# A change to a kernel

A Trainium2 kernel in raw Bass. Each change is traced through the code before it is run; then its result is given, and at the end why.

## The inputs

From the reference program:

~~~python
D_MODEL = 1024
BATCH = 1
SEQ = 256
DEPTH = 1
DEC_BATCH = 1
DEC_SEQ = 1024
PAST_LEN = 128
N_META = 16
D_MIX = D_MODEL
D_POOL = D_MIX // 4
POOL_WINDOWS = (2, 4, 8, 16)
N_POOL_GROUPS = len(POOL_WINDOWS)
D_POOL_GROUP = D_POOL // N_POOL_GROUPS
D_MLSTM = D_MIX - D_POOL
N_HEADS = 4
HEAD_DIM = D_MLSTM // N_HEADS
CHUNK = 64
CONV_K = 3
N_GATE = 4 * N_HEADS
N_IN = D_POOL + 4 * D_MLSTM + N_GATE
N_EXPERTS = 16
CAPACITY_FACTOR = 2
D_FF = D_MODEL
EPS = 1e-6
NEG = -1e30
kernel_name = "hybrid_pool_mlstm_ec_encoder"
_drawn_inputs = setup_inputs
def setup_inputs(seed: int = 0) -> dict:
    key = jax.random.key(seed)
    ks = jax.random.split(key, 20)
    f32 = jnp.float32
    nrm = lambda k, s, sc: jax.random.normal(k, s, f32) * sc
    gate_base = jnp.array([0.0, 0.0, 3.0, 3.0], f32)[None, :, None]
    return {
        "x_prompt": nrm(ks[0], (BATCH, SEQ, D_MODEL), 1.0),
        "x_sample": nrm(ks[1], (DEC_BATCH, DEC_SEQ, D_MODEL), 1.0),
        "meta_tokens": nrm(ks[2], (N_META, D_MODEL), 1.0),
        "norm1_g": 1.0 + nrm(ks[3], (DEPTH, D_MODEL), 0.02),
        "w_in": nrm(ks[4], (DEPTH, D_MODEL, N_IN), D_MODEL ** -0.5),
        "conv_w": nrm(ks[5], (DEPTH, CONV_K, 2 * D_MLSTM), CONV_K ** -0.5),
        "conv_b": nrm(ks[6], (DEPTH, 2 * D_MLSTM), 0.01),
        "gate_b": gate_base + nrm(ks[7], (DEPTH, 4, N_HEADS), 0.3),
        "pool_w": nrm(ks[8], (DEPTH, N_POOL_GROUPS, D_POOL_GROUP, D_POOL_GROUP), D_POOL_GROUP ** -0.5),
        "pool_scale": 1.0 + nrm(ks[9], (DEPTH, D_POOL), 0.02),
        "mh_norm_g": 1.0 + nrm(ks[10], (DEPTH, D_MLSTM), 0.02),
        "w_out": nrm(ks[11], (DEPTH, D_MIX, D_MODEL), D_MIX ** -0.5),
        "norm2_g": 1.0 + nrm(ks[12], (DEPTH, D_MODEL), 0.02),
        "w_router": nrm(ks[13], (DEPTH, D_MODEL, N_EXPERTS), D_MODEL ** -0.5),
        "w_gate": nrm(ks[14], (DEPTH, N_EXPERTS, D_MODEL, D_FF), D_MODEL ** -0.5),
        "w_up": nrm(ks[15], (DEPTH, N_EXPERTS, D_MODEL, D_FF), D_MODEL ** -0.5),
        "w_down": nrm(ks[16], (DEPTH, N_EXPERTS, D_FF, D_MODEL), D_FF ** -0.5),
        "final_g": 1.0 + nrm(ks[17], (D_MODEL,), 0.02),
    }
def setup_inputs(seed=0):
    import zlib
    import numpy as np
    out = dict(_drawn_inputs(seed))
    spreads = {}
    factors = {'norm1_g': 3.059,
     'conv_b': 37.131,
     'pool_scale': 4.212,
     'mh_norm_g': 11.78,
     'norm2_g': 3.659,
     'final_g': 8.214}
    for name, (base, spread) in spreads.items():
        noise = np.random.default_rng([zlib.crc32(name.encode()), seed]).standard_normal(out[name].shape)
        drawn = base * np.exp(spread * noise) if base else spread * noise
        out[name] = __import__('jax').numpy.asarray(drawn.astype(out[name].dtype))
    for name, factor in factors.items():
        out[name] = (out[name] * factor).astype(out[name].dtype)
    return out
~~~

## The kernel

This version passes the check below. Parts that the changes do not touch are left out, as marked.

~~~python
import math
import numpy as np
import concourse.bass as bass
from concourse import mybir
from concourse.alu_op_type import AluOpType as ALU
from contextlib import ExitStack
F32 = mybir.dt.float32
BF16 = mybir.dt.bfloat16
U32 = mybir.dt.uint32
ACT = mybir.ActivationFunctionType
AX = mybir.AxisListType
P = 128
D = 1024
KT = D // P
N_META, PAD = 16, 48
SEQ_P, SEQ_S = 256, 1024
BOUND = PAD + N_META + SEQ_P
T = BOUND + PAD + N_META + SEQ_S
NT = T // P
BT = BOUND // P
REAL = ((PAD, BOUND), (BOUND + PAD, T))
D_POOL, D_ML = 256, 768
HD = 192
PAIR = 2 * HD
VW = HD + 1
# ... lines 26 to 29 left out
EPS = 1e-6
NEG = -1e30
LN_SCALE = math.log(HD ** -0.5)
CHUNKS = ((0, 512), (512, 1024), (1024, T))
BW = 32
# ... lines 35 to 41 stand in the diff
        o[name] = at
        at += n
    o["end"] = at
    return o
def bank_plan():
    keys = []
    for i in range(NT):
        keys += [("x", i, 0), ("x", i, 1)]
    keys += [("par",)]
    for i in range(NT + 1):
        if i < NT:
            keys.append(("g", i))
        if i:
            keys.append(("gt", i - 1))
# ... lines 56 to 69 stand in the diff
        if i == 0:
            keys += [("yT", 0, 0), ("yT", 0, 1)]
        if i < NT:
            keys += [("wo", i, 0), ("wo", i, 1)]
            if i + 1 < NT:
                keys += [("yT", i + 1, 0), ("yT", i + 1, 1)]
# ... lines 76 to 78 left out
    plan, used = {}, [0, 0, 0]
    for n, key in enumerate(keys):
        used[n % 3] += 1
        plan[key] = (n % 3, used[n % 3])
# ... lines 83 to 85 left out
        self.eng, self.sem, self.n = eng, sem, 0
    def do(self, ins):
        ins.then_inc(self.sem, 1)
        self.n += 1
        return self.n
    def settle(self):
        self.eng.wait_ge(self.sem, self.n)
def encoder_program(nc, x_prompt, x_sample, meta, g1, w_in, conv_w, conv_b, gate_b, pool_w, pool_scale,
                    mh_g, w_out, g2, w_router, w_gate, w_up, w_down, final_g, rcount, y_prompt, y_sample):
    plan, off = bank_plan(), layout()
# ... lines 96 to 99 left out
    with ctx:
        def sb(name, shape, dt=F32):
            return ctx.enter_context(nc.sbuf_tensor(name, shape, dt))
        def sem(name):
            return ctx.enter_context(nc.semaphore(name))
        arena = sb("arena", [P, off["end"]])
        def area(name, n, parts=P, shift=0):
            a = off[name] + shift if isinstance(name, str) else name + shift
            return arena[0:parts, a:a + n]
# ... lines 109 to 113 left out
        par = sb("par", [P, 56])
        small = sb("small", [P, 96])
# ... lines 116 to 119 left out
        ps = [ctx.enter_context(nc.psum_tensor(f"bank{b}", [P, 512], F32)) for b in range(8)]
        hT = area("hT", KT * T).rearrange("p (k t) -> p k t", k=KT)
        qT = area("qT", 3 * T).rearrange("p (j t) -> p j t", j=3)
        kT = area("kT", 3 * T).rearrange("p (j t) -> p j t", j=3)
        qkT = (qT, kT)
        q1h = area("q1h", T)
        og = area("og", NT * PAIR).rearrange("p (i h d) -> p i h d", i=NT, h=2)
        v = area("v", NT * 2 * VW).rearrange("p (i h d) -> p i h d", i=NT, h=2)
        Cb = area("Cb", NT * 3 * VW).rearrange("p (i j d) -> p i j d", i=NT, j=3)
        Cf = area("Cf", 3 * VW).rearrange("p (j d) -> p j d", j=3)
        Wb = [area("W", KT * PAIR, shift=s * KT * PAIR).rearrange("p (k n) -> p k n", k=KT) for s in range(2)]
        Z = area("Z", 1424)
        negM = area("negM", T, NR)
        E = area("E", 512)
        Pm = area("Pm", 512)
        inter = area("inter", 4 * VW).rearrange("p (q d) -> p q d", q=4)
        num = area("num", 4 * VW).rearrange("p (q d) -> p q d", q=4)
        kw = area("kw", 2 * PAIR).rearrange("p (s h d) -> p s h d", s=2, h=2)
        hh = area("hh", 2 * PAIR).rearrange("p (s h d) -> p s h d", s=2, h=2)
# ... lines 139 to 146 stand in the diff
        prow = area("E", P, 48)
# ... lines 148 to 155 stand in the diff
        wout_in = sem("wout_in")
# ... lines 157 to 163 stand in the diff
        params_in = sem("params_in")
        prow_in, gw_in, gb_in = sem("prow_in"), sem("gw_in"), sem("gb_in")
        pool_par_in, mhg_in = sem("pool_par_in"), sem("mhg_in")
        zeroed = sem("zeroed")
        ident_done = sem("ident_done")
        masks_done = sem("masks_done")
        w_slot_in = [sem("w_slot0_in"), sem("w_slot1_in")]
        act_step, dve_step, pool_step = sem("act_step"), sem("dve_step"), sem("pool_step")
        rows_dve = sem("rows_dve")
        rows_act = sem("rows_act")
        rows_ready = sem("rows_ready")
        mixed_ready = sem("mixed_ready")
        pw_ready = sem("pw_ready")
        ypool_out = sem("ypool_out")
        centre_tap = sem("centre_tap")
# ... lines 179 to 185 stand in the diff
        y_scaled, y_out = sem("y_scaled"), sem("y_out")
        x_rows = {0: [(PAD, meta[:, :]), (64, x_prompt[0, 0:64, :])],
                  1: [(0, x_prompt[0, 64:192, :])],
# ... lines 189 to 197 stand in the diff
            return direction * BW + head
        def multiplied(eng, key):
            b, k = plan[key]
            eng.wait_ge(full[b], k)
        def read_out(eng, key):
            b, k = plan[key]
            eng.wait_ge(free[b], k)
        state_key = [k for p in range(2) for k in
                     [("cb1", p, i) for i in range(NT - 1, 0, -1)] + [("cf1", p, i) for i in range(NT)]]
# ... lines 207 to 213 stand in the diff
            def _(sp):
                w_view = w_in[0].rearrange("(k p) n -> p k n", p=P)
                def load_w(n):
                    c, w = w_blocks[n]
                    if n >= 2:
# ... lines 219 to 234 stand in the diff
                    for n, (what, d) in enumerate(((0, 0), (0, 1), (1, 0), (1, 1))):
                        src = gw[:, :, (2 * what + d) * 4:(2 * what + d) * 4 + 4]
                        c = what * NR + d * BW
                        sp.dma_start(Wg[:, :, c:c + 4], src).then_inc(gw_in, 16)
                        sp.dma_start(gb[d * BW:d * BW + 4, what:what + 1],
# ... lines 240 to 249 stand in the diff
                    sp.dma_start(psc[:, j, :], pool_scale[0:1, j * P:(j + 1) * P].to_broadcast([P, P])).then_inc(pool_par_in, 16)
                sp.dma_start(mhg, mh_g[0:1, 0:PAIR].to_broadcast([P, PAIR])).then_inc(mhg_in, 16)
# ... lines 252 to 262 stand in the diff
                                lo, hi = 4 * g, min(4 * g + 4, NT)
                                sp.dma_start(y_d[lo * P:hi * P, j * P:(j + 1) * P].rearrange("(i p) n -> p i n", p=P),
                                             ypool[:, 0:(hi - lo) * P].rearrange("p (i n) -> p i n", n=P)).then_inc(ypool_out, 16)
                    if n == 6:
                        sp.wait_ge(og_ready, NT)
                        sp.dma_start(mhg, mh_g[0:1, PAIR:D_ML].to_broadcast([P, PAIR])).then_inc(mhg_in, 16)
# ... lines 269 to 275 stand in the diff
                             area("og", NT * PAIR).rearrange("p (i n) -> p i n", i=NT)).then_inc(y_out, 16)
                sp.wait_ge(y_out, 32)
                sp.wait_ge(ypool_out, 96)
            @block.gpsimd
            def _(pool):
# ... lines 281 to 298 left out
                pool.tensor_tensor(pw[:, :, :], pw[:, :, :], psc[:, :, :], ALU.mult).then_inc(pw_ready, 1)
# ... lines 300 to 318 left out
                for p in range(2):
                    for i in range(NT):
# ... lines 321 to 323 left out
                        pool.tensor_tensor(og[:, i, :, :], og[:, i, :, :],
                                           mhg.rearrange("p (h d) -> p h d", h=2), ALU.mult).then_inc(og_ready, 1)
                    for i in range(NT):
                        pool.wait_ge(hh_ready, p * NT + i + 1)
                        pool.wait_ge(og_ready, p * NT + i + 1)
                        pool.tensor_tensor(og[:, i, :, :], og[:, i, :, :], hh[:, i % 2, :, :], ALU.mult).then_inc(y_raw, 1)
# ... lines 330 to 332 left out
                    pool.tensor_tensor(ogf, ogf, ss_h[:, :].unsqueeze(2).to_broadcast([P, 2 * NT, HD]), ALU.mult).then_inc(y_scaled, 1)
            @block.scalar
            def _(act):
                st = Steps(act, act_step)
                def evac(key, out, src, func=ACT.Copy, **kw_):
                    b, k = plan[key]
# ... lines 339 to 353 stand in the diff
                evac(("par",), par[:, 0:48], lambda b: b[:, 0:48])
                for i in range(NT):
                    evac(("g", i), gtok[:, i, :], lambda b: b[:, 0:2 * NR])
                act.wait_ge(rows_dve, 1)
# ... lines 358 to 361 left out
                act.activation(R[2], R[2], ACT.Ln, bias=1.0).then_inc(rows_act, 1)
                for j in range(2):
                    if j:
                        act.wait_ge(mixed_ready, 1)
                    for c, (lo, hi) in enumerate(CHUNKS):
                        b, k = plan[("u", j, c)]
                        act.wait_ge(full[b], k)
                        if j == 0 and c == 0:
                            act.wait_ge(zeroed, 3)
                        act.activation(U[:, 8 + lo:8 + hi], ps[b][:, 0:hi - lo], ACT.Copy).then_inc(free[b], 1)
# ... lines 372 to 387 left out
                def conv_centre(p, w, j):
# ... lines 389 to 391 left out
                    if n == 3:
                        b, k = plan[("po", 1, 2)]
                        act.wait_ge(full[b], k)
                    for c, (lo, hi) in enumerate(CHUNKS):
                        b, k = plan[("qk", p, w, j, c)]
                        act.wait_ge(full[b], k)
                        if n == 0 and c == 0:
                            act.wait_ge(zeroed, 4)
                        act.activation(Z[:, 1 + lo:1 + hi], ps[b][:, 0:hi - lo], ACT.Copy).then_inc(free[b], 1)
                    act.wait_ge(free[b], k)
                    ct = w * 6 + p * 3 + j
                    act.activation(qkT[w][:, j, :], Z[:, 1:1 + T], ACT.Identity, scale=par[:, 12 + ct:13 + ct],
                                   bias=par[:, 36 + ct:37 + ct]).then_inc(centre_tap, 1)
                def silu(p, w, j):
                    n = (p * 2 + w) * 3 + j
                    act.wait_ge(taps_done, n + 1)
                    if w == 0 and j == 1:
# ... lines 409 to 412 left out
                        act.memzero(qT[64:P, 1, :]).then_inc(silu_done, 1)
                    else:
                        act.activation(qkT[w][:, j, :], qkT[w][:, j, :], ACT.Silu).then_inc(silu_done, 1)
                def weigh_keys(key, p, i, d, n):
                    b, k = plan[key]
                    act.wait_ge(full[b], k)
# ... lines 419 to 423 left out
                    last.then_inc(free[b], 1)
                def decays(p, i, n):
                    act.wait_ge(full[3], n + 1)
                    if n:
                        read_out(act, ("S", (n - 1) // NT, (n - 1) % NT))
                    for q, (d, h) in enumerate(ORDER):
                        r = row(d, 2 * p + h)
                        last = act.activation(E[:, q * P:(q + 1) * P], ps[3][:, q * P:(q + 1) * P], ACT.Exp,
                                              bias=cols[:, i, 3, r:r + 1])
                    last.then_inc(free[3], 1)
                def square_hh(p, i):
# ... lines 435 to 437 left out
                    for h in range(2):
                        act.wait_ge(hh_sq, 2 * (p * NT + i) + h) if p + i + h else None
                        act.activation(junk_h, hh[:, i % 2, h, :], ACT.Square, accum_out=ss_h[:, 2 * i + h:2 * i + h + 1]).then_inc(hh_sq, 1)
                for p in range(2):
                    for w in range(2):
                        for j in range(3):
                            conv_centre(p, w, j)
# ... lines 445 to 450 stand in the diff
                                act.wait_ge(full[b], k)
                                if n:
                                    act.wait_ge(ypool_out, 16 * n)
                                wd = 512 if n % 3 < 2 else (NT - 8) * P
                                act.activation(ypool[:, 0:wd], ps[b][:, 0:wd], ACT.Copy).then_inc(free[b], 1)
                    if p == 0:
                        for i in range(NT):
                            evac(("rc", i), cols[:, i, :, :], lambda b: b[:, 0:4 * NR].rearrange("p (a n) -> p a n", a=4))
                        evac(("sp",), spc[:, :, :], lambda b: b[:, 0:12 * NT].rearrange("p (a n) -> p a n", a=12))
                        b, k = plan[("sp",)]
                        act.wait_ge(free[b], k)
                    for i in range(NT):
                        b, k = plan[("vo", p, i, 0)]
# ... lines 464 to 473 stand in the diff
                        n += 1
                    decays(p, 0, p * NT)
                    for i in range(NT):
                        weigh_keys(("kf", p, i), p, i, 0, n)
                        n += 1
                        m = p * NT + i
                        for half in range(2):
                            act.wait_ge(full[4 + half], m + 1)
                            if m and half == 0:
                                act.wait_ge(free[7], m)
                            for hd in range(2):
                                q = 2 * half + hd
                                r = row(ORDER[q][0], 2 * p + hd)
                                last = act.activation(inter[:, q, :], ps[4 + half][:, hd * VW:(hd + 1) * VW], ACT.Copy,
                                                      scale=cols[:, i, 0, r:r + 1])
                            last.then_inc(free[4 + half], 1)
# ... lines 490 to 493 left out
                    square_hh(p, NT - 1)
                    act.wait_ge(ms_ready, p + 1)
                    act.activation(ss_h[:, :], ss_h[:, :], ACT.Sqrt).then_inc(rms_ready, 1)
            @block.vector
# ... lines 498 to 524 stand in the diff
                st.do(dve.memset(R[6][0:4, BOUND:BOUND + 1], 0.0))
                st.do(dve.memset(R[6][BW:NR, T - BOUND:T - BOUND + 1], 0.0))
                for i in range(NT):
                    b, k = plan[("gt", i)]
                    dve.wait_ge(full[b], k)
                    src = ps[b][0:NR, 0:2 * P].rearrange("p (r t) -> p r t", r=2)
                    st.do(dve.tensor_copy(R01[0:BW, :, tile_cols(i)], src[0:BW, :, :]))
                    dve.tensor_copy(R01[BW:NR, :, tile_cols(NT - 1 - i)], src[BW:NR, :, ::-1]).then_inc(free[b], 1)
                dve.wait_ge(free[b], k)
                dve.memset(U[:, 0:8], 0.0)
                dve.memset(U[:, 8 + T:1424], 0.0).then_inc(zeroed, 1)
                dve.memset(Z[:, 0:1], 0.0)
                dve.memset(Z[:, 1 + T:2 + T], 0.0).then_inc(zeroed, 1)
# ... lines 538 to 585 left out
                def outer_taps(p, w, j):
# ... lines 587 to 592 left out
                    dve.scalar_tensor_tensor(o, Z[:, 2:2 + T], par[:, 24 + ct:25 + ct], o, ALU.mult, ALU.add).then_inc(taps_done, 1)
                def update_state(new, old, k0, k1, p, d, i):
                    for j in range(3):
                        b, k = plan[k0 if j < 2 else k1]
                        if j != 1:
                            dve.wait_ge(full[b], k)
# ... lines 599 to 603 left out
                        else:
                            last.then_inc(free[b], 1)
                    dve.wait_ge(free[b], k)
                for p in range(2):
# ... lines 608 to 610 left out
                    if p == 0:
                        b, k = plan[("rc", NT - 1)]
                        dve.wait_ge(full[b], k)
                        dve.memset(v[:, :, :, HD:VW], 1.0).then_inc(ones_set, 1)
                        st.do(dve.memset(Cb[:, NT - 1, :, :], 0.0))
                        b, k = plan[("sp",)]
                        dve.wait_ge(free[b], k)
# ... lines 618 to 621 left out
                    for i in range(NT):
                        m = p * NT + i
                        dve.wait_ge(free[3], m + 1)
                        b, k = plan[("S", p, i)]
                        dve.wait_ge(full[b], k)
                        if m:
                            dve.wait_ge(full[7], m)
                        S = ps[b][:, 0:2 * P].rearrange("p (h t) -> p h t", h=2).unsqueeze(1).to_broadcast([P, 2, 2, P])
                        e4 = E.rearrange("p (d h t) -> p d h t", d=2, h=2)
                        dve.tensor_tensor(Pm.rearrange("p (d h t) -> p d h t", d=2, h=2), S, e4, ALU.mult).then_inc(free[b], 1)
                        update_state(Cf, Cf, ("cf0", p, i), ("cf1", p, i), p, 0, i)
                        for half in range(2):
                            dve.wait_ge(free[4 + half], m + 1)
                            dve.wait_ge(full[6 + half], m + 1)
                            q = slice(2 * half, 2 * half + 2)
                            dve.tensor_tensor(num[:, q, :], ps[6 + half][:, 0:2 * VW].rearrange("p (q d) -> p q d", q=2),
                                              inter[:, q, :], ALU.add).then_inc(free[6 + half], 1)
                        dve.wait_ge(free[7], m + 1)
                        den = num[:, :, HD]
                        st.do(dve.scalar_tensor_tensor(small[:, 0:4], den, -1.0, den, ALU.mult, ALU.max))
                        st.settle()
                        for half, d in ((0, 1), (1, 0)):
                            r = row(d, 2 * p)
# ... lines 645 to 650 stand in the diff
                        st.settle()
                        for h in range(2):
                            st.do(dve.tensor_scalar(hh[:, i % 2, h, :], num[:, h, 0:HD], small[:, 8 + h:9 + h], None, ALU.mult))
                        st.settle()
                        for h in range(2):
                            st.do(dve.scalar_tensor_tensor(hh[:, i % 2, h, :], num[:, 2 + h, 0:HD], small[:, 10 + h:11 + h],
# ... lines 657 to 660 left out
                    dve.tensor_scalar(ss_h[:, :], ss_h[:, :], 1.0 / HD, EPS, ALU.mult, ALU.add).then_inc(ms_ready, 1)
# ... lines 662 to 664 left out
            def _(pe):
                def bank(key):
                    b, k = plan[key]
                    if k > 1:
                        pe.wait_ge(free[b], k - 1)
                    return b
                pe.wait_ge(ident_done, 1)
                for i in range(NT):
                    pe.wait_ge(xn_done, i + 1)
                    for h in range(2):
                        b = bank(("x", i, h))
                        for k in range(4):
                            c = (4 * h + k) * P
                            last = pe.transpose(ps[b][:, k * P:(k + 1) * P], xn[i % 2][:, c:c + P], ident[:, :])
                        last.then_inc(full[b], 1)
                pe.wait_ge(prow_in, 32)
# ... lines 681 to 688 stand in the diff
                        for k in range(KT):
                            last = pe.matmul(ps[b][:, 0:2 * NR], hT[:, k, tile_cols(i)], Wg[:, k, :], start=k == 0, stop=k == KT - 1)
                        last.then_inc(full[b], 1)
                    if i:
                        bg, kg = plan[("g", i - 1)]
                        pe.wait_ge(free[bg], kg)
# ... lines 695 to 697 left out
                        last.then_inc(full[b], 1)
                pe.wait_ge(w_slot_in[0], 16)
                for j in range(2):
                    for c, (lo, hi) in enumerate(CHUNKS):
# ... lines 702 to 704 left out
                        last.then_inc(full[b], 1)
                def state_products(k0, k1, p, i, n, d):
# ... lines 707 to 712 left out
                    pe.matmul(ps[b0][64:P, VW:2 * VW], kwf[:, HD:2 * P], v[:, i, 1, :], start=True, stop=True).then_inc(full[b0], 1)
                    b1 = bank(k1)
                    pe.matmul(ps[b1][:, 0:VW], kwf[:, 2 * P:3 * P], v[:, i, 1, :], start=True, stop=True).then_inc(full[b1], 1)
                def decay_exponents(p, i, n):
                    if n:
                        pe.wait_ge(free[3], n)
# ... lines 719 to 724 left out
                    last.then_inc(full[3], 1)
                def queries(h, i):
                    c = tile_cols(i)
                    return ((qT[:, 0, c], 0), (qT[:, 1, c], 1)) if h == 0 else ((q1h[:, c], 1), (qT[:, 2, c], 2))
                def transpose_keys(key, i):
                    b = bank(key)
# ... lines 731 to 740 stand in the diff
                                b = bank(("qk", p, w, j, c))
                                for k in range(KT):
# ... lines 743 to 748 stand in the diff
                                pe.wait_ge(mixed_ready, j + 1)
                                src = mix0 if j == 0 else PA[:, 8:8 + T]
                                for g in range(3):
                                    b = bank(("po", j, g))
                                    for a in range(4 * g, min(4 * g + 4, NT)):
                                        c = (a - 4 * g) * P
                                        last = pe.matmul(ps[b][:, c:c + P], src[:, tile_cols(a)], pw[:, j, :], start=True, stop=True)
                                    last.then_inc(full[b], 1)
                    if p == 0:
                        pe.wait_ge(rows_ready, 1)
                        for i in range(NT):
# ... lines 760 to 762 left out
                            last.then_inc(full[b], 1)
                        b = bank(("sp",))
                        for pp in range(2):
                            for d in range(2):
                                for j in range(3):
                                    a = ((pp * 2 + d) * 3 + j) * NT
                                    for h in ((0,), (0, 1), (1,))[j]:
                                        parts = slice(0, P) if j != 1 else slice(64 * h, 64 * h + 64)
                                        n = P if j != 1 else 64
                                        r = row(d, 2 * pp + h)
# ... lines 773 to 792 stand in the diff
                    for i in range(NT):
                        m = p * NT + i
                        b = bank(("S", p, i))
                        for h in range(2):
                            for a, (q, j) in enumerate(queries(h, i)):
                                last = pe.matmul(ps[b][:, h * P:(h + 1) * P], kT[:, j, tile_cols(i)], q,
                                                 start=a == 0, stop=a == 1)
                        last.then_inc(full[b], 1)
                        transpose_keys(("kf", p, i), i)
                        for half, d in ((0, 1), (1, 0)):
                            if m:
                                pe.wait_ge(free[4 + half], m)
# ... lines 805 to 810 left out
                            last.then_inc(full[4 + half], 1)
# ... lines 812 to 816 left out
                        for half in range(2):
                            if m:
                                pe.wait_ge(free[6 + half], m)
# ... lines 820 to 823 left out
                            last.then_inc(full[6 + half], 1)
# ... lines 825 to 852 left out
        with nc.Block() as block:
            @block.sync
            def _(sp):
                sp.dma_start(g2b, g2[0:1, :].to_broadcast([P, D])).then_inc(g2_in, 16)
                sp.dma_start(wr, w_router[0].rearrange("(k p) e -> p k e", p=P)).then_inc(wr_in, 16)
                def load(i):
# ... lines 859 to 865 left out
                    for p0, src in x_rows[i]:
                        sp.dma_start(x_t[i % 2][p0:p0 + src.shape[0], :], src).then_inc(x3_in[i % 2], 16)
# ... lines 868 to 883 left out
            def _(act):
# ... lines 885 to 887 left out
                def move(key, out):
                    multiplied(act, key)
                    act.activation(out, ps[plan[key][0]][:, :], ACT.Copy).then_inc(free[plan[key][0]], 1)
# ... lines 891 to 896 left out
                for i in range(NT + 1):
                    if i < NT:
# ... lines 899 to 907 left out
                        act.activation(small[:, 32 + i:33 + i], small[:, 16 + i:17 + i], ACT.Sqrt).then_inc(x2_sq, 1)
                    if i:
# ... lines 910 to 913 left out
                        act.activation(L[:, i - 1, :], ps[b][:, 0:NE], ACT.Copy).then_inc(free[b], 1)
                act.wait_ge(soft_dve, 1)
                act.activation(L, L, ACT.Exp).then_inc(soft_act, 1)
                for g in range(3):
# ... lines 918 to 920 left out
                    act.activation(AF[:, 512 * g:512 * g + w], ps[b][0:NE, 0:w], ACT.Copy).then_inc(free[b], 1)
            @block.vector
            def _(dve):
                st = Steps(dve, topk_step)
                dve.memset(x_t[0][0:64, :], 0.0).then_inc(x3_clear, 1)
                for i in range(NT):
# ... lines 927 to 935 left out
                    for h in range(2):
# ... lines 937 to 939 left out
                        dve.tensor_tensor(x2[i % 2][:, c], ps[b][:, :], x_t[i % 2][:, c], ALU.add).then_inc(free[b], 1)
# ... lines 941 to 947 left out
                    dve.scalar_tensor_tensor(t_t[i % 2], x2[i % 2], small[:, 48 + i:49 + i], g2b, ALU.mult, ALU.mult).then_inc(t_ready, 1)
# ... lines 949 to 957 left out
                dve.tensor_tensor(L, L, smx[:, :].unsqueeze(2).to_broadcast([P, NT, NE]), ALU.mult).then_inc(aff_ready, 1)
# ... lines 959 to 984 left out
            def _(pe):
                def bank(key):
                    b, k = plan[key]
                    if k > 1:
                        pe.wait_ge(free[b], k - 1)
                    return b
                def transposes(name, i, src):
                    for h in range(2):
# ... lines 993 to 996 left out
                        last.then_inc(full[b], 1)
# ... lines 998 to 1270 left out
~~~

## The check

Each version is built for the chip and then run in the instruction-level simulator with its race detector on. The run must end, and the outputs must be finite and agree with the reference within bounds. A version can fail by a data race, a semaphore race, a deadlock, NaN or inf, wrong values, a read of memory that it has not written, or a refusal by the build. The simulator fills memory that was never written with NaN and refuses most reads of bytes that still belong to an earlier tile.

## Change 1, to the kernel above

~~~diff
--- before.py
+++ after.py
@@ -35,7 +35,7 @@
 NR = BW + 4
 def layout():
     o, at = {}, 0
-    for name, n in (("hT", KT * T), ("qT", 3 * T), ("kT", 3 * T), ("og", NT * PAIR), ("v", NT * 2 * VW + 2),
+    for name, n in (("hT", KT * T), ("qT", 3 * T), ("kT", 3 * 1424), ("og", NT * PAIR), ("v", NT * 2 * VW + 2),
                     ("Cb", NT * 3 * VW + 1), ("W", 2 * KT * PAIR), ("Z", 1424), ("negM", T), ("E", 512),
                     ("Pm", 512), ("inter", 4 * VW), ("num", 4 * VW), ("kw", 2 * PAIR), ("Cf", 3 * VW + 1),
                     ("hh", 2 * PAIR), ("mhg", PAIR), ("q1h", T), ("pw", 2 * P), ("junk", HD)):
@@ -56,14 +56,17 @@
     keys += [("u", j, c) for j in range(2) for c in range(3)]
     for p in range(2):
         keys += [("qk", p, 0, j, c) for j in range(3) for c in range(3)]
+        keys += [("vo", p, i, 1) for i in range(NT)]
         if p == 0:
             keys += [("po", j, g) for j in range(2) for g in range(3)]
         keys += [("qk", p, 1, j, c) for j in range(3) for c in range(3)]
         if p == 0:
             keys += [("rc", i) for i in range(NT)] + [("sp",)]
-        keys += [("vo", p, i, w) for w in range(2) for i in range(NT)]
+        keys += [("vo", p, i, 0) for i in range(NT)]
+        keys += [("kb", p, NT - 1)]
         for i in range(NT - 1, 0, -1):
-            keys += [("kb", p, i), ("cb0", p, i), ("cb1", p, i)]
+            keys += [("kb", p, i - 1)] if i > 1 else []
+            keys += [("cb0", p, i), ("cb1", p, i)]
         for i in range(NT):
             keys += [("S", p, i), ("kf", p, i), ("cf0", p, i), ("cf1", p, i)]
     for i in range(NT + 1):
@@ -139,8 +142,8 @@
         mhg = area("mhg", PAIR)
         Wg = area("kw", KT * 2 * NR).rearrange("p (k n) -> p k n", k=KT)
         pw = area("pw", 2 * P).rearrange("p (j n) -> p j n", j=2)
-        psc = area("num", 2 * P).rearrange("p (j n) -> p j n", j=2)
-        xin = [area("qT", D, shift=s * D) for s in range(2)]
+        psc = area("Cf", 2 * P).rearrange("p (j n) -> p j n", j=2)
+        xin = [area("og", D, shift=i * D) for i in range(4)] + [area("v", D, shift=i * D) for i in range(NT - 4)]
         xn = [area("qT", D, shift=(2 + s) * D) for s in range(2)]
         g1b = area("kT", D)
         gtok = area("Z", NT * 2 * NR).rearrange("p (i n) -> p i n", i=NT)
@@ -148,8 +151,8 @@
         R = [area("v", T, NR, shift=n * T) for n in range(7)]
         R01 = area("v", 2 * T, NR).rearrange("p (r t) -> p r t", r=2)
         U, PA, PB = (area("kT", 1424, shift=n * 1424) for n in range(3))
-        rc_t = area("kT", T, shift=3 * 1424)
-        mix0 = area("kT", T, shift=3 * 1424 + T)
+        rc_t = area("E", T)
+        mix0 = area("E", T, shift=T)
         ypool = area("hh", 512)
         junk_h = area("junk", HD)
         wout = area(0, KT * D).rearrange("p (k n) -> p k n", k=KT)
@@ -157,7 +160,7 @@
         junk_b = area(47 * D, D)
         full = [sem(f"bank{b}_full") for b in range(8)]
         free = [sem(f"bank{b}_free") for b in range(8)]
-        x_in = [sem("x_in0"), sem("x_in1")]
+        x_in = [sem(f"x_in{i}") for i in range(NT)]
         x_clear = sem("x_clear")
         sq_done = sem("sq_done")
         xn_done = sem("xn_done")
@@ -179,7 +182,7 @@
         taps_done = sem("taps_done")
         silu_done = sem("silu_done")
         og_ready = sem("og_ready")
-        ones_set = sem("ones_set")
+        ones_set, eps_set, pw_zeroed = sem("ones_set"), sem("eps_set"), sem("pw_zeroed")
         hh_ready, hh_sq = sem("hh_ready"), sem("hh_sq")
         y_raw = sem("y_raw")
         ms_ready, rms_ready, rs_ready = sem("ms_ready"), sem("rms_ready"), sem("rs_ready")
@@ -189,9 +192,7 @@
                   2: [(0, x_prompt[0, 192:256, :]), (112, meta[:, :])]}
         for i in range(3, NT):
             x_rows[i] = [(0, x_sample[0, (i - 3) * P:(i - 2) * P, :])]
-        def x_count(i):
-            return 16 * sum(len(x_rows[n]) for n in range(i % 2, i + 1, 2))
-        w_blocks = [(0, D_POOL)] + [(D_POOL + w * D_ML + p * PAIR, PAIR) for p in range(2) for w in range(4)]
+        w_blocks = [(0, D_POOL)] + [(D_POOL + w * D_ML + p * PAIR, PAIR) for p in range(2) for w in (0, 3, 1, 2)]
         def tile_cols(i):
             return slice(i * P, (i + 1) * P)
         def row(direction, head):
@@ -207,7 +208,7 @@
         kw_key = [k for p in range(2) for k in
                   [("kb", p, i) for i in range(NT - 1, 0, -1)] + [("kf", p, i) for i in range(NT)]]
         block_last = [("u", 1, 2)] + [k for p in range(2) for k in
-                                      (("qk", p, 0, 2, 2), ("qk", p, 1, 2, 2), ("vo", p, NT - 1, 0), ("vo", p, NT - 1, 1))]
+                                      (("qk", p, 0, 2, 2), ("vo", p, NT - 1, 1), ("qk", p, 1, 2, 2), ("vo", p, NT - 1, 0))]
         ORDER = [(1, 0), (1, 1), (0, 0), (0, 1)]
         with nc.Block() as block:
             @block.sync
@@ -219,16 +220,15 @@
                         multiplied(sp, block_last[n - 2])
                     sp.dma_start(Wb[n % 2][:, :, 0:w], w_view[:, :, c:c + w]).then_inc(w_slot_in[n % 2], 16)
                 def load_x(i):
-                    if i in (0, BT):
-                        sp.wait_ge(x_clear, 1 if i == 0 else 2)
-                    if i >= 2:
-                        sp.wait_ge(xn_done, i - 1)
-                        sp.wait_ge(sq_done, i - 1)
+                    if i == 0:
+                        sp.wait_ge(x_clear, 2)
                     for p0, src in x_rows[i]:
-                        sp.dma_start(xin[i % 2][p0:p0 + src.shape[0], :], src).then_inc(x_in[i % 2], 16)
+                        sp.dma_start(xin[i][p0:p0 + src.shape[0], :], src).then_inc(x_in[i], 16)
                 load_x(1)
                 load_x(0)
+                load_x(2)
                 sp.dma_start(g1b, g1[0:1, :].to_broadcast([P, D])).then_inc(params_in, 16)
+                load_x(3)
                 sp.wait_ge(zeroed, 2)
                 gw = w_in[0][:, 3328:3344].rearrange("(k p) n -> p k n", p=P)
                 with nc.allow_non_contiguous_dma(reason="gate columns"):
@@ -240,10 +240,11 @@
                                      gate_b[0, 2 * what + d:2 * what + d + 1, :].rearrange("a h -> h a")).then_inc(gb_in, 16)
                 sp.dma_start(prow[0:36, :], conv_w[0].rearrange("k (c p) -> (k c) p", p=P)).then_inc(prow_in, 16)
                 sp.dma_start(prow[36:48, :], conv_b[0].rearrange("(c p) -> c p", p=P)).then_inc(prow_in, 16)
+                for i in range(4, NT):
+                    load_x(i)
                 load_w(0)
-                for i in range(2, NT):
-                    load_x(i)
                 load_w(1)
+                sp.wait_ge(pw_zeroed, 1)
                 for j in range(2):
                     for g in range(2):
                         sp.dma_start(pw[64 * g:64 * g + 64, j, 64 * g:64 * g + 64], pool_w[0, 2 * j + g, :, :]).then_inc(pool_par_in, 16)
@@ -252,11 +253,13 @@
                 for j in range(2):
                     if j:
                         sp.wait_ge(mixed_ready, 1)
+                    else:
+                        read_out(sp, ("par",))
                     for g in range(2):
                         sp.dma_start(rc_t[64 * g:64 * g + 64, :], rcount[2 * j + g:2 * j + g + 1, :].to_broadcast([64, T])).then_inc(params_in, 16)
                 for n in range(2, len(w_blocks)):
                     load_w(n)
-                    if n == 3:
+                    if n == 4:
                         for j in range(2):
                             for g in range(3):
                                 read_out(sp, ("po", j, g))
@@ -269,7 +272,7 @@
                         sp.wait_ge(y_scaled, 1)
                         sp.dma_start(y_d[:, D_POOL:D_POOL + PAIR].rearrange("(i p) n -> p i n", p=P),
                                      area("og", NT * PAIR).rearrange("p (i n) -> p i n", i=NT)).then_inc(y_out, 16)
-                multiplied(sp, ("vo", 1, NT - 1, 1))
+                multiplied(sp, ("vo", 1, NT - 1, 0))
                 sp.dma_start(wout, w_out[0].rearrange("(k p) n -> p k n", p=P)).then_inc(wout_in, 16)
                 sp.wait_ge(y_scaled, 2)
                 sp.dma_start(y_d[:, D_POOL + PAIR:D].rearrange("(i p) n -> p i n", p=P),
@@ -339,15 +342,14 @@
                     act.wait_ge(full[b], k)
                     return act.activation(out, src(ps[b]), func, **kw_).then_inc(free[b], 1)
                 def move_xT(i):
-                    for h in range(2):
-                        evac(("x", i, h), hT[:, 4 * h:4 * h + 4, tile_cols(i)], lambda b: b[:, :].rearrange("p (k t) -> p k t", k=4))
+                    evac(("x", i, 0), hT[:, 0:4, tile_cols(i)], lambda b: b[:, :].rearrange("p (k t) -> p k t", k=4))
                 for i in range(NT):
-                    act.wait_ge(x_in[i % 2], x_count(i))
-                    st.do(act.activation(area("Pm", D), xin[i % 2], ACT.Square, accum_out=small[:, i:i + 1]))
-                    st.settle()
-                    st.do(act.activation(small[:, 16 + i:17 + i], small[:, i:i + 1], ACT.Copy, scale=1.0 / D, bias=EPS))
-                    st.settle()
-                    act.activation(small[:, 32 + i:33 + i], small[:, 16 + i:17 + i], ACT.Sqrt).then_inc(sq_done, 1)
+                    act.wait_ge(x_in[i], 16 * len(x_rows[i]))
+                    st.do(act.activation(area("Pm", D), xin[i], ACT.Square, accum_out=small[:, i:i + 1]))
+                    if i == 0:
+                        act.wait_ge(eps_set, 1)
+                    st.settle()
+                    act.activation(small[:, 32 + i:33 + i], small[:, i:i + 1], ACT.Sqrt, scale=1.0 / D, bias=small[:, 94:95]).then_inc(sq_done, 1)
                     if i:
                         move_xT(i - 1)
                 move_xT(NT - 1)
@@ -445,6 +447,11 @@
                             silu(p, w, j)
                             if p == 0 and w == 0 and j == 0:
                                 gate_rows()
+                        if w == 0:
+                            if p == 1:
+                                act.wait_ge(y_out, 16)
+                            for i in range(NT):
+                                evac(("vo", p, i, 1), og[:, i, :, :], lambda b: b[:, 0:PAIR].rearrange("p (h d) -> p h d", h=2), ACT.Sigmoid)
                         if p == 0 and w == 0:
                             for n in range(6):
                                 b, k = plan[("po", n // 3, n % 3)]
@@ -464,10 +471,6 @@
                         if i == 0:
                             act.wait_ge(ones_set, 1)
                         evac(("vo", p, i, 0), v[:, i, :, 0:HD], lambda b: b[:, 0:PAIR].rearrange("p (h d) -> p h d", h=2))
-                    if p == 1:
-                        act.wait_ge(y_out, 16)
-                    for i in range(NT):
-                        evac(("vo", p, i, 1), og[:, i, :, :], lambda b: b[:, 0:PAIR].rearrange("p (h d) -> p h d", h=2), ACT.Sigmoid)
                     n = p * (2 * NT - 1)
                     for i in range(NT - 1, 0, -1):
                         weigh_keys(("kb", p, i), p, i, 1, n)
@@ -498,27 +501,31 @@
             def _(dve):
                 st = Steps(dve, dve_step)
                 dve.memset(xin[0][0:64, :], 0.0).then_inc(x_clear, 1)
+                dve.memset(xin[BT][64:P, :], 0.0).then_inc(x_clear, 1)
+                dve.memset(small[:, 94:95], EPS).then_inc(eps_set, 1)
                 dve.memset(Wg[:, :, :], 0.0).then_inc(zeroed, 1)
                 dve.memset(gb[:, :], 0.0).then_inc(zeroed, 1)
                 st.do(dve.memset(q1h[0:64, :], 0.0))
-                st.do(dve.memset(pw[:, :, :], 0.0))
+                dve.memset(pw[:, :, :], 0.0).then_inc(pw_zeroed, 1)
                 st.do(dve.memset(small[:, 95:96], LN_SCALE))
                 dve.wait_ge(ident_done, 1)
                 st.do(dve.tensor_copy(ident_b[:, :], ident[:, :]))
+                def move_xT(i):
+                    multiplied(dve, ("x", i, 1))
+                    b = plan[("x", i, 1)][0]
+                    dve.tensor_copy(hT[:, 4:8, tile_cols(i)], ps[b][:, :].rearrange("p (k t) -> p k t", k=4)).then_inc(free[b], 1)
                 for i in range(NT):
-                    if i == BT:
-                        dve.wait_ge(xn_done, 1)
-                        dve.wait_ge(sq_done, 1)
-                        dve.memset(xin[0][64:P, :], 0.0).then_inc(x_clear, 1)
                     dve.wait_ge(sq_done, i + 1)
                     st.do(dve.reciprocal(small[:, 48 + i:49 + i], small[:, 32 + i:33 + i]))
                     if i == 0:
                         dve.wait_ge(params_in, 16)
                     if i >= 2:
-                        b, k = plan[("x", i - 2, 1)]
-                        dve.wait_ge(full[b], k)
-                    st.settle()
-                    dve.scalar_tensor_tensor(xn[i % 2], xin[i % 2], small[:, 48 + i:49 + i], g1b, ALU.mult, ALU.mult).then_inc(xn_done, 1)
+                        multiplied(dve, ("x", i - 2, 1))
+                    st.settle()
+                    dve.scalar_tensor_tensor(xn[i % 2], xin[i], small[:, 48 + i:49 + i], g1b, ALU.mult, ALU.mult).then_inc(xn_done, 1)
+                    if i:
+                        move_xT(i - 1)
+                move_xT(NT - 1)
                 st.do(dve.memset(R[6], 1.0))
                 st.settle()
                 st.do(dve.memset(R[6][:, 0:T:P], 0.0))
@@ -645,6 +652,8 @@
                             st.do(dve.tensor_tensor(small[:, 4 + 2 * half:6 + 2 * half], small[:, 2 * half:2 * half + 2], cols[:, i, 2, r:r + 2], ALU.max))
                         st.settle()
                         st.do(dve.reciprocal(small[:, 8:12], small[:, 4:8]))
+                        if m == 0:
+                            dve.wait_ge(ypool_out, 96)
                         if m >= 2:
                             dve.wait_ge(hh_sq, 2 * (m - 1))
                             dve.wait_ge(y_raw, m - 1)
@@ -681,8 +690,8 @@
                 b = bank(("par",))
                 pe.transpose(ps[b][:, 0:48], prow[0:48, :], ident[0:48, 0:48]).then_inc(full[b], 1)
                 pe.wait_ge(gw_in, 64)
-                b, k = plan[("x", NT - 1, 1)]
-                pe.wait_ge(free[b], k)
+                for h in range(2):
+                    read_out(pe, ("x", NT - 1, h))
                 for i in range(NT + 1):
                     if i < NT:
                         b = bank(("g", i))
@@ -731,10 +740,17 @@
                     for j in range(3):
                         last = pe.transpose(ps[b][:, j * P:(j + 1) * P], kT[:, j, tile_cols(i)], ident[:, :])
                     last.then_inc(full[b], 1)
+                def tokens_by_block(p, w, nb):
+                    pe.wait_ge(w_slot_in[nb % 2], 16 * (nb // 2 + 1))
+                    for i in range(NT):
+                        b = bank(("vo", p, i, w))
+                        for k in range(KT):
+                            last = pe.matmul(ps[b][:, 0:PAIR], hT[:, k, tile_cols(i)], Wb[nb % 2][:, k, :], start=k == 0, stop=k == KT - 1)
+                        last.then_inc(full[b], 1)
                 pe.wait_ge(masks_done, 1)
                 for p in range(2):
                     for w in range(2):
-                        nb = 1 + 4 * p + w
+                        nb = 1 + 4 * p + 2 * w
                         pe.wait_ge(w_slot_in[nb % 2], 16 * (nb // 2 + 1))
                         for j in range(3):
                             for c, (lo, hi) in enumerate(CHUNKS):
@@ -743,6 +759,8 @@
                                     last = pe.matmul(ps[b][:, 0:hi - lo], Wb[nb % 2][:, k, j * P:(j + 1) * P], hT[:, k, lo:hi],
                                                      start=k == 0, stop=k == KT - 1)
                                 last.then_inc(full[b], 1)
+                        if w == 0:
+                            tokens_by_block(p, 1, 2 + 4 * p)
                         if p == 0 and w == 0:
                             pe.wait_ge(pw_ready, 1)
                             for j in range(2):
@@ -773,20 +791,15 @@
                                         last = pe.matmul(ps[b][parts, a:a + NT], ident[0:NR, r:r + 1].to_broadcast([NR, n]),
                                                          S1[:, :], start=True, stop=True)
                         last.then_inc(full[b], 1)
-                    for w in range(2):
-                        nb = 3 + 4 * p + w
-                        pe.wait_ge(w_slot_in[nb % 2], 16 * (nb // 2 + 1))
-                        for i in range(NT):
-                            b = bank(("vo", p, i, w))
-                            for k in range(KT):
-                                last = pe.matmul(ps[b][:, 0:PAIR], hT[:, k, tile_cols(i)], Wb[nb % 2][:, k, :], start=k == 0, stop=k == KT - 1)
-                            last.then_inc(full[b], 1)
+                    tokens_by_block(p, 0, 4 + 4 * p)
                     n = p * (2 * NT - 1)
                     pe.wait_ge(silu_done, 6 * (p + 1))
                     b, k = plan[("vo", p, NT - 1, 0)]
                     pe.wait_ge(free[b], k)
+                    transpose_keys(("kb", p, NT - 1), NT - 1)
                     for i in range(NT - 1, 0, -1):
-                        transpose_keys(("kb", p, i), i)
+                        if i > 1:
+                            transpose_keys(("kb", p, i - 1), i - 1)
                         state_products(("cb0", p, i), ("cb1", p, i), p, i, n, 1)
                         n += 1
                     decay_exponents(p, 0, p * NT)
~~~

### Trace

1. Diff in order.
 - `layout`: "kT" grows from 4224 to 4272 words.
 - `bank_plan`: ("vo",p,i,1) moves after the q block, ("vo",p,i,0) stays after "sp", and each "kb" goes one step ahead of its "cb".
 - `psc` moves to "Cf"; `xin` becomes eleven tiles in "og" and "v"; `rc_t` and `mix0` move to "E".
 - `x_in` becomes eleven semaphores; `eps_set` and `pw_zeroed` are new; `x_count` goes.
 - `w_blocks` and `block_last` are reordered.
 - SP: x loads lose slot waits, pw waits `pw_zeroed`, rcount waits "par", ypool stores move to `n == 4`, and wout waits ("vo",1,NT-1,0).
 - ScalarE: half of `move_xT`, a fused Sqrt, and early Sigmoid reads.
 - VectorE: two early clears, the other half of `move_xT`, and a `ypool_out` wait before hh.
 - PE: two `read_out` waits, `tokens_by_block`, and early key transposes.

2. Numbers: BOUND=320, T=1408, NT=11, BT=2. Word offsets: qT 11264, kT 15488, og 19760, v 23984, Cb 28232, W 34602, Z 40746, negM 42170, E 43578, Pm 44090, inter 44602, num 45374, kw 46146, Cf 46914, hh 47494, end 50502. U, PA and PB take 3*1424=4272 words, exactly kT. Growth is 192 bytes per partition; the other tensors are partly unprinted, so no total can be formed.

3. xin: four tiles occupy 19760..23856 inside og; seven occupy 23984..31152, in v and Cb. Could R overwrite a tile still being read? `R[6]` starts at 23984+8448=32432, past the tiles. `R01` is written after full of ("gt",i), which follows PE's transposes, hence every xn_done; the Square reads settle before sq_done. No reader remains.

4. Clears: VectorE clears `xin[0][0:64]` and `xin[2][64:P]`, bringing x_clear to 2. SP issues tile 1, waits for 2, then tiles 0 and 2. Tile 0 rows 48..127 and tile 2 rows 0..63 and 112..127 arrive by DMA; the remainder is zero. ScalarE waits for 32 on tile 0, 16 on tile 1, 32 on tile 2 and 16 on tile 10, the full sum each time. The Trainium skill's DMA page says only the full count means landed; no partial count is used.

5. Sqrt: `scale=1.0 / D, bias=small[:, 94:95]` has its bias written by the EPS memset, ordered by `eps_set`. `small[:, i]` comes from Square, settled. The value equals the former two-step one. Column 94 lies outside the printed columns 0..58 and 95.

6. Split move_xT: ("x",i,h) has plan index 2i+h. Can two engines raising free[b] confuse a wait? On bank 0 indices 0, 3, 6, 9 alternate ScalarE and VectorE. Each evacuation waits for its own full count, and PE raises that only after free>=k-1, so increments are chained. The two concurrent readers are in different banks.

7. Can that loop hang? At i=5 VectorE scales tile 5, then waits for ("x",4,1), index 9, whose bank predecessor is 6=("x",3,0), moved by ScalarE after Sqrt 4. ("x",4,0), index 8, needs 5=("x",2,1), moved by VectorE at trip 3. ScalarE's wait for ("x",4,0) needs xn_done 5, from VectorE's trip 4, which needs only sq_done 5. At i=0 neither moves; the last pair follows the loops. No cycle.

8. Gates read all of hT. PE waits for index 20 (bank 2, count 7) and 21 (bank 0, count 8). Bank 1's last x key, 19, is covered when "par", index 22, count 8, makes `bank` wait for free[1]>=7. All three banks are covered.

9. rc_t spans 43578..44986, over prow, the Square junk (44090..45114) and part of inter. Its first load waits for "par" read out, which follows PE's read of prow and the settled squares. The j=1 load waits mixed_ready 1. params_in 16 can still mean only g1b for VectorE's first wait: the rcount loads depend on par, which comes later.

10. mix0 spans 44986..46394 and overlaps Wg (46146..46722) by 248 words. Is Wg still being read? U is loaded by ScalarE after it evacuated every ("g",i), so the gate matmuls are done before pooling has input. The pooling lines are left out, but their input is U. E, inter, num and kw in their later roles follow full of the "po" keys, in ScalarE order, and for VectorE the free of "sp".

11. psc at 46914..47170 clears Wg's end. Pool's product precedes pw_ready, which PE awaits before po. The printed Cf accesses come after the free of "sp"; its initialisation is in left-out lines. pw zeros precede the DMAs by `pw_zeroed`.

12. Weights: blocks 1..4 are q, o, k, v. PE uses nb=1 (slot 1, 16), nb=2 (slot 0, 32), nb=3 (slot 1, 32), nb=4 (slot 0, 48). `block_last[1..4]` is q, vo1, k, vo0, matching each slot's last reader. For p=1: nb 5, 6, 7, 8 with 48, 64, 64, 80. These match the issue counts.

13. SP stalls: at n=4 it waits full of ("vo",0,10,1), then reads ypool pieces out; block 3 is already requested, so PE's k block is not starved. At n=6, blocks 5 and 6 are loaded before it waits y_scaled 1. ScalarE's p=1 Sigmoid waits y_out 16, stored after y_scaled 1, which needs only p=0 work. Block 7 waits only for q of p=1, block 8 for vo1. No loop closes.

14. og at p=0 is written before po; rc_t and mix0 no longer sit there. At p=1 y_out 16 protects it. v is written after rc, sp and ones_set as before. ypool shares hh: SP's six stores give 96, and VectorE waits for 96 before the first hh write.

15. Plan against PE order: q, vo1, po, k, rc, sp, vo0, kb10, kb9, cb10, kb8, cb9, ... kb1, cb2, cb1. With kb10 in bank x: kb9 x+1, cb0_10 x+2, cb1_10 x, kb8 x+1. At p=0, kb8 needs kb9 weighed into kw slot 1, which needs no older product, and kb7 needs kb8 weighed, its slot 0 released after cb1_10, issued earlier. At the end cb0_1 follows kb1 in its bank, and cb1_1 follows cb0_2. The waits inside `state_products` and `weigh_keys` are left out; the printed key lists keep their order.

16. wout overwrites 0..8192 of hT after ("vo",1,10,0), now the last hT reader. Offsets in the second block are absolute, after the block boundary.

17. No fault follows from the printed lines. Riskiest is mix0 over the gate weights Wg, closed by ScalarE's evacuation of every ("g",i) before its first U write; next is hh against the ypool stores, closed by `dve.wait_ge(ypool_out, 96)`. Residual doubt rests on left-out lines touching E, num or Cf early. The forecast is a pass.

Verdict before the run: it passes the check (chance of passing: 82 in 100).

### Result

The version passed the check.

## Why change 1 passed

A near version failed with a data race:

~~~text
RaceCondition: Single-core race (core 0)
WRITE(arena) without proper synchronization with prior op WRITE(arena) which is DVE instruction #7, but this WRITE is only synchronized with DVE instructions through #5. The current op is SDMA packets on HWDGE queue of SP (qSPDynamicHW) engines 0,1,2,3,4,5,6,7,8,9,10,11,12,13,14,15 (#26 on engine 0).
Prior Instruction I-1272 : DVE Memset out=[dt.float32@arena_set+50006:[[50454, 128], [1, 256]]] mode=Const constant=0  update:S[dve_step]++1
[cut]
~~~

From that version to this one (the hunks that bear on the fault; 15 others are left out):

~~~diff
--- before.py
+++ after.py
@@ -182,5 +183,5 @@
         silu_done = sem("silu_done")
         og_ready = sem("og_ready")
-        ones_set, eps_set = sem("ones_set"), sem("eps_set")
+        ones_set, eps_set, pw_zeroed = sem("ones_set"), sem("eps_set"), sem("pw_zeroed")
         hh_ready, hh_sq = sem("hh_ready"), sem("hh_sq")
         y_raw = sem("y_raw")
@@ -244,4 +245,5 @@
                 load_w(0)
                 load_w(1)
+                sp.wait_ge(pw_zeroed, 1)
                 for j in range(2):
                     for g in range(2):
@@ -502,5 +507,5 @@
                 dve.memset(gb[:, :], 0.0).then_inc(zeroed, 1)
                 st.do(dve.memset(q1h[0:64, :], 0.0))
-                st.do(dve.memset(pw[:, :, :], 0.0))
+                dve.memset(pw[:, :, :], 0.0).then_inc(pw_zeroed, 1)
                 st.do(dve.memset(small[:, 95:96], LN_SCALE))
                 dve.wait_ge(ident_done, 1)
~~~

The easiest place to break is the zero fill of `pw` against SP's `pool_w` loads. In the kernel before the change, `load_x(i)` for i ≥ 2 ran `sp.wait_ge(xn_done, i - 1)` ahead of those loads. VectorE reaches `xn_done` only after `st.settle()`, and `st.do` had counted the `pw` memset. The change gives each x tile its own buffer and drops these waits, so without `sp.wait_ge(pw_zeroed, 1)` SP's last printed wait on VectorE before the loads is `sp.wait_ge(zeroed, 2)`.

The near version shows the gap. Its memset writes 256 words at 50006, which is `pw` in that layout, and it increments `dve_step`, on which SP has no printed wait. In VectorE's order the two x clears, `EPS`, `Wg` and `gb` are #1 to #5, `q1h` is #6 and `pw` is #7. `zeroed` 2 reaches exactly #5, as the message says. The second writer is a DMA on SP's queue, likely a `pool_w` load, since its line is cut.

This version writes `dve.memset(pw[:, :, :], 0.0).then_inc(pw_zeroed, 1)` and SP runs `sp.wait_ge(pw_zeroed, 1)` first. The rule comes from the message, and the Trainium skill's DMA page agrees: a DMA's semaphore wait happens on the issuing sequencer, so SP itself must wait.

On a chip. No chip run of this version is shown, and a pass in the simulator leaves that open.

The trace in hindsight. The forecast was right. Step 11 closed the real risk with "pw zeros precede the DMAs by `pw_zeroed`", and step 1 noted that the x loads lose their slot waits, but no step said that those `xn_done` waits had ordered the `pw` fill before the `pool_w` loads, and step 17 ranked `mix0` over `Wg` and the `hh` stores as riskier.

Step 7 is false where it says trip 4 "needs only sq_done 5": that trip also runs `multiplied(dve, ("x", i - 2, 1))`, here ("x",2,1), which still closes no cycle.

Steps 10, 11 and 15 leaned on left-out lines for pooling, the initialisation of `Cf`, and the waits in `state_products` and `weigh_keys`; the pass settles those doubts for the simulator only.

To carry over. When loads get their own buffers and their slot waits are deleted, check every later DMA on that issuing queue for an earlier engine write, such as a zero fill, that only those waits had ordered. A count on the writer's own step semaphore orders nothing for a queue that waits, directly or through another engine, neither on it nor on anything the writer signals later.
